# A change to a kernel

A Trainium2 kernel in Tile. Each change is traced through the code before it is run; then its result is given, and at the end why.

## The inputs

From the reference program:

~~~python
D_MODEL = 1024
BATCH = 1
SEQ = 256
DEPTH = 2
N_A_LAYERS = (DEPTH + 1) // 2
N_B_LAYERS = DEPTH - N_A_LAYERS
HEAD_DIM = 64
MEM_HEADS = 4
MEM_WIDTH = MEM_HEADS * HEAD_DIM
PRIMARY_WIDTH = D_MODEL - MEM_WIDTH
B_HEADS = PRIMARY_WIDTH // HEAD_DIM
CONV_CH = PRIMARY_WIDTH
CONV_WIDTH = 31
D_FF = 256 * ((8 * D_MODEL // 3 + 255) // 256)
MOBA_BLOCK = 256
MOBA_TOPK = 3
Q_CHUNK = 16
ROPE_THETA = 500000.0
ROPE_DIM = HEAD_DIM // 4
EPS = 1e-6
kernel_name = 'conformer_conv_moba_yoco_hybrid'
_drawn_inputs = setup_inputs
def setup_inputs(seed: int = 0) -> dict:
    key = jax.random.key(seed)
    it = iter(jax.random.split(key, 64))
    def w(shape, fan_in):
        return jax.random.normal(next(it), shape, jnp.float32) * fan_in ** -0.5
    def gain(shape):
        return 1.0 + 0.01 * jax.random.normal(next(it), shape, jnp.float32)
    def bias(shape):
        return 0.01 * jax.random.normal(next(it), shape, jnp.float32)
    x = jax.random.normal(next(it), (BATCH, SEQ, D_MODEL), jnp.float32)
    mem = jax.random.normal(next(it), (BATCH, 256, D_MODEL), jnp.float32)
    offsets = jax.random.randint(next(it), (BATCH, 1), 0, 8192, dtype=jnp.int32)
    positions = (offsets + jnp.arange(SEQ, dtype=jnp.int32)[None, :]).astype(jnp.int32)
    return {
        'x': x, 'mem': mem, 'positions': positions,
        'ffn1_norm_g': gain((DEPTH, D_MODEL)),
        'ffn1_w_gate': w((DEPTH, D_MODEL, D_FF), D_MODEL),
        'ffn1_w_up': w((DEPTH, D_MODEL, D_FF), D_MODEL),
        'ffn1_w_down': w((DEPTH, D_FF, D_MODEL), D_FF),
        'mix_norm_g': gain((DEPTH, D_MODEL)),
        'mem_norm_g': gain((DEPTH, D_MODEL)),
        'w_mem_kv': w((DEPTH, D_MODEL, 2 * MEM_WIDTH), D_MODEL),
        'mem_q_norm_g': gain((DEPTH, HEAD_DIM)),
        'mem_k_norm_g': gain((DEPTH, HEAD_DIM)),
        'w_o': w((DEPTH, PRIMARY_WIDTH + MEM_WIDTH, D_MODEL), PRIMARY_WIDTH + MEM_WIDTH),
        'ffn2_norm_g': gain((DEPTH, D_MODEL)),
        'ffn2_w_gate': w((DEPTH, D_MODEL, D_FF), D_MODEL),
        'ffn2_w_up': w((DEPTH, D_MODEL, D_FF), D_MODEL),
        'ffn2_w_down': w((DEPTH, D_FF, D_MODEL), D_FF),
        'a_w_in': w((N_A_LAYERS, D_MODEL, 2 * CONV_CH + MEM_WIDTH), D_MODEL),
        'a_dw_kernel': w((N_A_LAYERS, CONV_WIDTH, 1, CONV_CH), CONV_WIDTH),
        'a_dw_bias': bias((N_A_LAYERS, CONV_CH)),
        'a_ln_g': gain((N_A_LAYERS, CONV_CH)),
        'a_ln_b': bias((N_A_LAYERS, CONV_CH)),
        'kv_norm_g': gain((D_MODEL,)),
        'w_kv': w((D_MODEL, 2 * PRIMARY_WIDTH), D_MODEL),
        'k_norm_g': gain((HEAD_DIM,)),
        'b_w_in': w((N_B_LAYERS, D_MODEL, PRIMARY_WIDTH + MEM_WIDTH), D_MODEL),
        'b_q_norm_g': gain((N_B_LAYERS, HEAD_DIM)),
    }
def setup_inputs(seed=0):
    import zlib
    import numpy as np
    out = dict(_drawn_inputs(seed))
    spreads = {}
    factors = {'ffn1_norm_g': 8.0,
     'mix_norm_g': 8.0,
     'mem_norm_g': 8.0,
     'mem_q_norm_g': 8.0,
     'mem_k_norm_g': 8.0,
     'ffn2_norm_g': 8.0,
     'a_dw_bias': 35.936,
     'a_ln_g': 64.0,
     'a_ln_b': 64.0,
     'kv_norm_g': 34.272,
     'k_norm_g': 35.813,
     'b_q_norm_g': 38.359}
    for name, (base, spread) in spreads.items():
        noise = np.random.default_rng([zlib.crc32(name.encode()), seed]).standard_normal(out[name].shape)
        drawn = base * np.exp(spread * noise) if base else spread * noise
        out[name] = __import__('jax').numpy.asarray(drawn.astype(out[name].dtype))
    for name, factor in factors.items():
        out[name] = (out[name] * factor).astype(out[name].dtype)
    return out
~~~

## The kernel

This version passes the check below.

~~~python
from contextlib import ExitStack
import numpy as np
import concourse.bass as bass
import concourse.tile as tile
from concourse import mybir
from concourse._compat import with_exitstack
F32 = mybir.dt.float32
F32R = mybir.dt.float32r
BF16 = mybir.dt.bfloat16
I32 = mybir.dt.int32
AF = mybir.ActivationFunctionType
ALU = mybir.AluOpType
AX = mybir.AxisListType
P = 128
DM = 1024
KD = DM // P
SEQ = 256
NT = SEQ // P
DFF = 2816
KF = DFF // P
HD = 64
MEM_HEADS = 4
MW = MEM_HEADS * HD
PW = DM - MW
BH = PW // HD
NPAIR = BH // 2
CC = PW // P
TAPS = 31
PAD = TAPS - 1
ROT = 16
HALF = ROT // 2
EPS = 1e-6
SCALE = HD ** -0.5
CH = 2048
HC = 1024
NEG = -1e30
SPLIT_CHUNKS = 2
DVE_TAPS = (12, 31, 0, 31, 16, 4)
POOL_TAPS = (19, 0, 31, 0, 15, 0)
PE_TAPS = TAPS - DVE_TAPS[-1] - POOL_TAPS[-1]
MEM_AT = 9
LO_POOL = 4
Q_AT = 6
INV_FREQ = [float.fromhex(h) for h in (
    "0x1.0000000000000p+0", "0x1.8d27600000000p-3", "0x1.3411900000000p-5", "0x1.ddee9e0000000p-8",
    "0x1.72ba420000000p-10", "0x1.1f91f00000000p-12", "0x1.be21880000000p-15", "0x1.5a0f4e0000000p-17")]
TWO_PI = 6.283185307179586
PI_1 = 6.28125
PI_2 = 0.0019340515136718750
PI_3 = TWO_PI - PI_1 - PI_2
ROUND = 12582912.0
V_FFN1, V_MIX, V_MEM, V_FFN2, V_KV = 0, 16, 32, 48, 64
V_TAP = 72
V_CB = V_TAP + CC * TAPS
V_LG = V_CB + CC
V_LB = V_LG + CC
NV = V_LB + CC
TAP_PE = V_TAP + CC * TAPS - PE_TAPS
G_MQ, G_MK, G_K, G_Q = 0, 2, 4, 5
NG = 6
C_ID, C_MASK, C_FREQ = 0, P, 2 * P
NCONST = 2 * P + HALF
@with_exitstack
def tile_kernel(ctx: ExitStack, tc: tile.TileContext, w, xT, memT, pos, vec, hg, const, out):
    nc = tc.nc
    cp = ctx.enter_context(tc.tile_pool(name="cp", bufs=1))
    wp = ctx.enter_context(tc.tile_pool(name="wp", bufs=3))
    yp = ctx.enter_context(tc.tile_pool(name="yp", bufs=2))
    tp = ctx.enter_context(tc.tile_pool(name="tp", bufs=2))
    ps = ctx.enter_context(tc.tile_pool(name="ps", bufs=2, space=bass.MemoryType.PSUM))
    cst = cp.tile([P, NCONST], F32, name="cst")
    vt = cp.tile([P, NV], F32, name="vt")
    gt = cp.tile([P, NG * HD], F32, name="gt")
    pt = cp.tile([P, NT], I32, name="pt")
    x = cp.tile([P, KD, SEQ], F32, name="x")
    mT = cp.tile([P, KD, SEQ], F32, name="mT", tag="t8k")
    ident = cst[:, C_ID:C_ID + P]
    onec = cp.tile([P, 1], F32, name="onec")
    nc.vector.memset(onec, 1.0 / DM)
    warm = cp.tile([P, 1], F32, name="warm")
    nc.scalar.activation(warm, onec, AF.Silu)
    nc.scalar.dma_start(vt[:, :V_TAP], vec[:, :V_TAP])
    raw0 = wp.tile([P, CH], F32, name="raw0", tag="raw", bufs=3)
    nc.sync.dma_start(x[:, :2], xT[:, :2])
    nc.sync.dma_start(raw0[:, :HC // 2], w[0][:, :HC // 2])
    nc.sync.dma_start(x[:, 2:4], xT[:, 2:4])
    nc.sync.dma_start(raw0[:, HC // 2:HC], w[0][:, HC // 2:HC])
    nc.sync.dma_start(x[:, 4:6], xT[:, 4:6])
    nc.sync.dma_start(x[:, 6:], xT[:, 6:])
    nc.sync.dma_start(raw0[:, HC:], w[0][:, HC:])
    onel = cp.tile([P, 1], F32, name="onel")
    nc.vector.memset(onel, 1.0 / PW)
    onem = cp.tile([P, P], F32, name="onem")
    nc.vector.memset(onem, 1.0 / PW)
    mhalf = cp.tile([P, 16], F32, name="mhalf")
    nc.vector.memset(mhalf, -0.5)
    state = {"chunk": 0, "half": 0, "raw": None, "order": False, "last": None}
    def behind(i, other):
        tc.add_manual_dep(i.ins, other.ins.name,
                          mybir.DependencyInfo(mybir.DependencyClass.NoSync, mybir.DependencyReason.DATA),
                          reason="issue order")
    def in_order(i):
        if state["order"] and state["last"] is not None:
            behind(i, state["last"])
        state["last"] = i
    def tables(func):
        behind(nc.scalar.activation(warm, onec, func), state["func"])
    def mmul(*a, **k):
        i = nc.tensor.matmul(*a, **k)
        in_order(i)
        return i
    def transp(*a, **k):
        in_order(nc.tensor.transpose(*a, **k))
    def load_chunk(n):
        if n == 0:
            return raw0
        raw = wp.tile([P, CH], F32, name=f"raw{n}", tag="raw", bufs=3)
        if n < 3:
            nc.sync.dma_start(raw[:, :HC], w[n][:, :HC])
            state["sync"] = nc.sync.dma_start(raw[:, HC:], w[n][:, HC:])
        else:
            state["sync"] = nc.sync.dma_start(raw, w[n])
        return raw
    def raw_chunk():
        assert state["half"] == 0
        state["chunk"] += 1
        return load_chunk(state["chunk"] - 1)
    def half_chunk(lo_after=None):
        n, h = state["chunk"], state["half"]
        if h == 0:
            state["raw"] = load_chunk(n)
        raw = state["raw"][:, h * HC:(h + 1) * HC]
        wh = wp.tile([P, HC], F32R, name=f"wh{n}_{h}", tag="wh", bufs=4)
        wl = wp.tile([P, HC], F32R, name=f"wl{n}_{h}", tag="wl", bufs=4)
        q = HC // 2 if n == 0 and h == 0 else HC
        for c in range(0, HC, q):
            s = slice(c, c + q)
            state["act"] = nc.scalar.activation(wh[:, s], raw[:, s], AF.Copy)
            if lo_after is None:
                state["dve"] = nc.vector.tensor_tensor(wl[:, s], raw[:, s], wh[:, s].bitcast(F32), op=ALU.subtract)
        if lo_after is None:
            pass
        else:
            behind(nc.gpsimd.tensor_tensor(wl, raw, wh.bitcast(F32), op=ALU.subtract), lo_after)
        state["chunk"], state["half"] = (n, 1) if h == 0 else (n + 1, 0)
        return wh, wl
    def tiles_of(n_half, n_lo=0, lo_after=None):
        for n in range(n_half):
            wh, wl = half_chunk(lo_after if n < n_lo else None)
            for i in range(8):
                yield wh[:, i * P:(i + 1) * P], wl[:, i * P:(i + 1) * P]
    def mm3(o, wt, yh, yl, k, first, last):
        h, l = wt
        mmul(o, h, yh[:, k], start=first, stop=False)
        mmul(o, h, yl[:, k], start=False, stop=False)
        mmul(o, l, yh[:, k], start=False, stop=last)
    def mm_group(o, y):
        for k, wt in enumerate(tiles_of(1)):
            mm3(o[:, :SEQ], wt, y[0], y[1], k, k == 0, k == KD - 1)
    def mm3_tok(o, wh, wl, yh, yl, t, k, n, first, last):
        s = slice(t * P, (t + 1) * P)
        c = slice(k % 4 * n, (k % 4 + 1) * n)
        mmul(o, yh[:, k, s], wh[:, c], start=first, stop=False)
        mmul(o, yh[:, k, s], wl[:, c], start=False, stop=False)
        mmul(o, yl[:, k, s], wh[:, c], start=False, stop=last)
    def psum(name, tag="mm", bufs=4):
        return ps.tile([P, 512], F32, name=name, tag=tag, bufs=bufs)
    def y_tiles(name):
        return (yp.tile([P, KD, SEQ], F32R, name=name + "h", tag="yh"),
                yp.tile([P, KD, SEQ], F32R, name=name + "l", tag="yl"))
    def y_both(name):
        return y_tiles(name) + (yp.tile([P, KD, SEQ], F32, name=name + "w", tag="yl"),)
    def scaled_split(y, src, k, g, on_dve=False):
        if len(y) == 3:
            yh, yl, yw = y
            nc.scalar.activation(yw[:, k], src, AF.Copy, scale=vt[:, g + k:g + k + 1])
            nc.scalar.activation(yh[:, k], yw[:, k], AF.Copy)
            nc.vector.tensor_tensor(yl[:, k], yw[:, k], yh[:, k].bitcast(F32), op=ALU.subtract)
            return
        yh, yl = y
        if on_dve:
            nc.vector.tensor_scalar(yh[:, k], src, vt[:, g + k:g + k + 1], None, op0=ALU.mult)
        else:
            nc.scalar.activation(yh[:, k], src, AF.Copy, scale=vt[:, g + k:g + k + 1])
        nc.vector.scalar_tensor_tensor(yl[:, k], src, vt[:, g + k:g + k + 1], yh[:, k].bitcast(F32),
                                       op0=ALU.mult, op1=ALU.subtract)
    def square_sum(name, acc, src, first):
        if first:
            nc.scalar.activation(acc, src, AF.Square)
        else:
            sq = tp.tile([P, SEQ], F32, name=name, tag="sq")
            nc.scalar.activation(sq, src, AF.Square)
            nc.gpsimd.tensor_tensor(acc, acc, sq, op=ALU.add)
    def rstd_cols(name, acc):
        pr = psum(name + "p", "aux", 2)
        for i in range(NT):
            mmul(pr[:, i:i + 1], acc[:, i * P:(i + 1) * P], onec, start=True, stop=True)
        v = tp.tile([P, NT], F32, name=name + "v", tag="rv")
        nc.vector.tensor_scalar(v, pr[:, :NT], EPS, None, op0=ALU.add)
        state["stat"] = state["last"]
        r = tp.tile([P, NT], F32, name=name, tag="rc", bufs=3)
        nc.gpsimd.tensor_tensor(r, v, mhalf[:, :NT], op=ALU.pow)
        return r
    def bcast_rows(name, r):
        pb = psum(name + "p", "aux", 2)
        for i in range(NT):
            transp(pb[:, i * P:(i + 1) * P], r[:, i:i + 1].to_broadcast([P, P]), ident)
        state["rows"] = state["last"]
        rb = tp.tile([P, SEQ], F32, name=name, tag="rb")
        nc.vector.tensor_copy(rb, pb[:, :SEQ])
        return rb
    def norm_stats(name, acc):
        r = rstd_cols(name + "r", acc)
        return r, bcast_rows(name + "b", r)
    def new_acc(name):
        return tp.tile([P, SEQ], F32, name=name, tag="acc")
    def ffn(name, y, acc, nexts, store=False, both=False, hook=None, after=None):
        yh, yl = y
        hh = cp.tile([P, KF, SEQ], F32R, name=name + "hh", tag="hh")
        hl = cp.tile([P, KF, SEQ], F32R, name=name + "hl", tag="hl")
        rb, first = None, acc is None
        for j in range(KF):
            if hook and j > 1:
                with tc.issue_after(state["act"].ins), tc.issue_after(state["dve"].ins), \
                        tc.issue_after(state["sync"].ins):
                    hook(j)
            pg, pu = psum(f"{name}g{j}"), psum(f"{name}u{j}")
            for o in (pg, pu):
                if first and j == 1:
                    with tc.issue_after(state["stat" if o is pg else "rows"].ins):
                        mm_group(o, y)
                else:
                    mm_group(o, y)
                if acc is None:
                    acc = new_acc(name + "acc0")
                    with tc.issue_after(state["act"].ins):
                        nc.scalar.dma_start(cst, const)
                        for k in range(KD):
                            square_sum(f"{name}q0{k}", acc, x[:, k], k == 0)
            if rb is None:
                _, rb = norm_stats(name + "n", acc)
            g = tp.tile([P, SEQ], F32, name=f"{name}gs{j}", tag="g")
            nc.vector.tensor_tensor(g, pg[:, :SEQ], rb, op=ALU.mult)
            s = tp.tile([P, SEQ], F32, name=f"{name}s{j}", tag="s")
            state["func"] = nc.scalar.activation(s, g, AF.Silu)
            h = tp.tile([P, SEQ], F32, name=f"{name}h{j}", tag="h")
            nc.vector.tensor_tensor(h, pu[:, :SEQ], s, op=ALU.mult)
            nc.scalar.activation(hh[:, j], h, AF.Copy)
            nc.vector.tensor_tensor(hl[:, j], h, hh[:, j].bitcast(F32), op=ALU.subtract)
        if after:
            tables(after)
        ys = [(y_both if both else y_tiles)(f"{name}y{i}") for i in range(len(nexts))]
        acc = new_acc(name + "acc")
        it = tiles_of(KD * KF // 8)
        for m in range(KD):
            po = psum(f"{name}o{m}")
            for k in range(KF):
                mm3(po[:, :SEQ], next(it), hh, hl, k, k == 0, k == KF - 1)
            d = tp.tile([P, SEQ], F32, name=f"{name}d{m}", tag="g")
            nc.vector.scalar_tensor_tensor(d, po[:, :SEQ], 0.5, rb, op0=ALU.mult, op1=ALU.mult)
            nc.vector.tensor_tensor(x[:, m], d, x[:, m], op=ALU.add)
            if store:
                nc.sync.dma_start(out[m], x[:, m])
                continue
            for yy, g in zip(ys, nexts):
                scaled_split(yy, x[:, m], m, g)
            square_sum(f"{name}q{m}", acc, x[:, m], m == 0)
        return ys, acc
    def heads_norm(name, t, n):
        sq = tp.tile([P, MW], F32, name=name + "q", tag="sq")
        nc.scalar.activation(sq[:, :n * HD], t, AF.Square)
        ms = tp.tile([P, 4], F32, name=name + "m", tag="ms")
        nc.vector.tensor_reduce(ms[:, :n], sq[:, :n * HD].rearrange("p (h d) -> p h d", d=HD), axis=AX.X, op=ALU.add)
        return ms
    def rope(name, q3, t):
        n = q3.shape[1]
        a = tp.tile([P, 4, ROT], F32, name=name + "a", tag="ra")
        b = tp.tile([P, 4, ROT], F32, name=name + "b", tag="rbb")
        nc.vector.tensor_tensor(a[:, :n], q3[:, :, :ROT], cosT[:, t, None, :].to_broadcast([P, n, ROT]), op=ALU.mult)
        nc.vector.tensor_tensor(b[:, :n, :HALF], q3[:, :, HALF:ROT],
                                sinT[:, t, None, :HALF].to_broadcast([P, n, HALF]), op=ALU.mult)
        nc.vector.tensor_tensor(b[:, :n, HALF:], q3[:, :, :HALF],
                                sinT[:, t, None, HALF:].to_broadcast([P, n, HALF]), op=ALU.mult)
        nc.vector.tensor_tensor(q3[:, :, :ROT], a[:, :n], b[:, :n], op=ALU.add)
    def gain_b(g, n):
        return gt[:, None, g * HD:(g + 1) * HD].to_broadcast([P, n, HD])
    def to_heads_T(name, src, dst, pair0, t):
        pp = psum(name, "aux", 2)
        for i in range(2):
            transp(pp[:, i * P:(i + 1) * P], src[:, i * P:(i + 1) * P], ident)
        nc.scalar.activation(dst[:, pair0:pair0 + 2, t * P:(t + 1) * P],
                             pp[:, :2 * P].rearrange("p (a b) -> p a b", a=2), AF.Copy)
    def proj_tok(name, y, use):
        os_ = [psum(f"{name}{t}") for t in range(NT)]
        if len(y) == 3:
            raw = raw_chunk()
            for k in range(KD):
                for t in range(NT):
                    mmul(os_[t][:, :MW], y[2][:, k, t * P:(t + 1) * P], raw[:, k * MW:(k + 1) * MW],
                                     start=k == 0, stop=k == KD - 1)
            for t in range(NT):
                use(t, os_[t][:, :MW])
            return
        yh, yl = y[:2]
        for k in range(KD):
            if k % 4 == 0:
                wh, wl = half_chunk()
            for t in range(NT):
                mm3_tok(os_[t][:, :MW], wh, wl, yh, yl, t, k, MW, k == 0, k == KD - 1)
        for t in range(NT):
            use(t, os_[t][:, :MW])
    def keys(name, y, r, g, dst, pair0, rot):
        def use(t, o):
            tt = tp.tile([P, MW], F32, name=f"{name}t{t}", tag="tok")
            nc.scalar.activation(tt, o, AF.Copy, scale=r[:, t:t + 1])
            ms = heads_norm(f"{name}s{t}", tt, 4)
            v = tp.tile([P, 4], F32, name=f"{name}v{t}", tag="hv")
            nc.vector.tensor_scalar(v, ms, 1.0 / HD, EPS, op0=ALU.mult, op1=ALU.add)
            rk = tp.tile([P, 4], F32, name=f"{name}r{t}", tag="hr")
            nc.gpsimd.tensor_tensor(rk, v, mhalf[:, :4], op=ALU.pow)
            t3 = tt.rearrange("p (h d) -> p h d", d=HD)
            nc.vector.tensor_tensor(t3, t3, rk[:, :, None].to_broadcast([P, 4, HD]), op=ALU.mult)
            nc.gpsimd.tensor_tensor(t3, t3, gain_b(g, 4), op=ALU.mult)
            if rot:
                rope(f"{name}o{t}", t3, t)
            to_heads_T(f"{name}p{t}", tt, dst, pair0, t)
        proj_tok(name + "k", y, use)
    def values(name, y, r, dst, col0):
        def use(t, o):
            nc.scalar.activation(dst[:, t, col0:col0 + MW], o, AF.Copy, scale=r[:, t:t + 1])
        proj_tok(name + "v", y, use)
    def queries(name, y, r, g, dst, pair0, cdst, head0, rot, defer=None):
        def use(t, o):
            ms = heads_norm(f"{name}s{t}", o, 4)
            qg = tp.tile([P, MW], F32, name=f"{name}t{t}", tag="tok")
            q3 = qg.rearrange("p (h d) -> p h d", d=HD)
            nc.vector.tensor_tensor(q3, o.rearrange("p (h d) -> p h d", d=HD), gain_b(g, 4), op=ALU.mult)
            r2 = tp.tile([P, 1], F32, name=f"{name}r2{t}", tag="r2")
            nc.vector.tensor_scalar(r2, r[:, t:t + 1], r[:, t:t + 1], 1.0 / HD, op0=ALU.mult, op1=ALU.mult)
            v = tp.tile([P, 4], F32, name=f"{name}v{t}", tag="hv")
            nc.vector.tensor_scalar(v, ms, r2, EPS, op0=ALU.mult, op1=ALU.add)
            rq = tp.tile([P, 4], F32, name=f"{name}r{t}", tag="hr")
            nc.gpsimd.tensor_tensor(rq, v, mhalf[:, :4], op=ALU.pow)
            nc.vector.tensor_scalar(cdst[:, head0:head0 + 4, t], rq, r[:, t:t + 1], SCALE, op0=ALU.mult, op1=ALU.mult)
            if rot:
                rope(f"{name}o{t}", q3, t)
            def turn():
                to_heads_T(f"{name}p{t}", qg, dst, pair0, t)
            if defer is None:
                turn()
            else:
                defer.append(turn)
        proj_tok(name + "q", y, use)
    def attend_pair(name, qT, cq, head0, kT, v, vcol0, pair, cat, kc, causal):
        po = {}
        def steps(e):
            hs = slice(e * HD, (e + 1) * HD)
            h = head0 + e
            S = psum(f"{name}s{e}", "sc", 2)
            if causal:
                spans = ((0, P), (P, 3 * P))
                width = 3 * P
            else:
                spans = ((0, SEQ), (SEQ, 2 * SEQ))
                width = 2 * SEQ
            for t, (lo, hi) in enumerate(spans):
                mmul(S[:, lo:hi], qT[hs, pair, t * P:(t + 1) * P], kT[hs, pair, :hi - lo],
                     start=True, stop=not causal)
                if causal:
                    mmul(S[:, hi - P:hi], identb, maskb, start=False, stop=True)
            mx = tp.tile([P, NT], F32, name=f"{name}m{e}", tag="mx")
            if causal:
                for t, (lo, hi) in enumerate(spans):
                    nc.vector.tensor_reduce(mx[:, t:t + 1], S[:, lo:hi], axis=AX.X, op=ALU.max)
            else:
                nc.vector.tensor_reduce(mx, S.rearrange("p (t k) -> p t k", t=NT), axis=AX.X, op=ALU.max)
            nb = tp.tile([P, NT], F32, name=f"{name}n{e}", tag="nb")
            nc.vector.scalar_tensor_tensor(nb, mx, -1.0, cq[:, h, :], op0=ALU.mult, op1=ALU.mult)
            pr = tp.tile([P, 512], F32, name=f"{name}p{e}", tag="pr")
            sm = tp.tile([P, NT], F32, name=f"{name}u{e}", tag="sm")
            for t, (lo, hi) in enumerate(spans):
                state["func"] = nc.scalar.activation(pr[:, lo:hi], S[:, lo:hi], AF.Exp, bias=nb[:, t:t + 1],
                                     scale=cq[:, h, t:t + 1], accum_out=sm[:, t:t + 1])
            rs = tp.tile([P, NT], F32, name=f"{name}rs{e}", tag="rs")
            nc.vector.reciprocal(rs, sm)
            for t, (lo, hi) in enumerate(spans):
                nc.vector.tensor_scalar(pr[:, lo:hi], pr[:, lo:hi], rs[:, t:t + 1], None, op0=ALU.mult)
            yield
            pp = psum(f"{name}pp{e}", "aux", 2)
            if causal:
                blocks = ((0, 0), (P, P), (2 * P, 2 * P))
            else:
                blocks = ((0, 0), (P, 2 * P), (2 * P, P), (3 * P, 3 * P))
            for src, dst in blocks:
                transp(pp[:, dst:dst + P], pr[:, src:src + P], ident)
            pT = tp.tile([P, 512], F32, name=f"{name}t{e}", tag="pT")
            if e:
                nc.vector.tensor_copy(pT[:, :width], pp[:, :width])
            else:
                nc.scalar.activation(pT[:, :width], pp[:, :width], AF.Copy)
            yield
            if e == 0:
                po[0] = psum(name + "o")
            o = po[0]
            vc = slice(vcol0 + e * HD, vcol0 + (e + 1) * HD)
            mmul(o[hs, :SEQ], v[:, 0, vc], pT[:, :SEQ], start=True, stop=False)
            if causal:
                mmul(o[hs, P:SEQ], v[:, 1, vc], pT[:, SEQ:SEQ + P], start=False, stop=True)
            else:
                mmul(o[hs, :SEQ], v[:, 1, vc], pT[:, SEQ:], start=False, stop=True)
            if e == 1:
                ch, cl = cat
                nc.scalar.activation(ch[:, kc], o[:, :SEQ], AF.Copy)
                nc.vector.tensor_tensor(cl[:, kc], o[:, :SEQ], ch[:, kc].bitcast(F32), op=ALU.subtract)
            yield
        return steps(0), steps(1)
    def run(pair):
        for st in pair:
            for _ in st:
                pass
    def mem_prep(layer):
        y = y_tiles(f"my{layer}")
        for k in range(KD):
            scaled_split(y, mT[:, k], k, V_MEM + layer * KD)
        return y
    def mem_kv(layer, y, rm):
        kT = cp.tile([P, 2, SEQ], F32, name=f"mk{layer}", tag="mk")
        v = cp.tile([P, NT, MW], F32, name=f"mv{layer}", tag="mv")
        keys(f"mk{layer}", y, rm, G_MK + layer, kT, 0, False)
        values(f"mv{layer}", y, rm, v, 0)
        return kT, v
    def out_proj(name, cat, g, *lo):
        pos = [psum(f"{name}o{i}") for i in range(KD // 2)]
        o = [pos[m // 2][:, m % 2 * SEQ:(m % 2 + 1) * SEQ] for m in range(KD)]
        it = tiles_of(KD, *lo)
        first = {}
        def mm(m, k, last):
            (h, l), (yh, yl) = next(it), cat
            i = mmul(o[m], h, yh[:, k], start=m % 2 == 0 and k == CC, stop=False, skip_group_check=True)
            if k == CC:
                first[m] = i
                if m % 2:
                    behind(i, first[m - 1])
            mmul(o[m], h, yl[:, k], start=False, stop=False, skip_group_check=True)
            mmul(o[m], l, yh[:, k], start=False, stop=last, skip_group_check=True)
        for m in range(KD):
            for k in range(CC, KD):
                mm(m, k, False)
        yield
        ys = y_tiles(name + "y")
        acc = new_acc(name + "acc")
        for m in range(KD):
            for k in range(CC):
                mm(m, k, k == CC - 1)
            nc.vector.tensor_tensor(x[:, m], o[m], x[:, m], op=ALU.add)
            scaled_split(ys, x[:, m], m, g)
            square_sum(f"{name}q{m}", acc, x[:, m], m == 0)
        yield ys, acc
    y = y_tiles("y0")
    for k in range(KD):
        scaled_split(y, x[:, k], k, V_FFN1, k % 2 == 1)
    kv0 = []
    def prepare(j):
        if j == MEM_AT:
            my = mem_prep(0)
            kv0.extend(mem_kv(0, my, rm))
        if j >= 10:
            for i in range((j - 10) * 4, min((j - 9) * 4, PE_TAPS)):
                nc.scalar.activation(diag[:, i], ident, AF.Copy, scale=vt[:, TAP_PE + i:TAP_PE + i + 1])
        if j != 5:
            return
        nc.sync.dma_start(vt[:, V_TAP:], vec[:, V_TAP:])
        nc.sync.dma_start(pt, pos)
        nc.sync.dma_start(gt, hg)
        nc.sync.dma_start(mT, memT)
        nc.vector.tensor_copy(identb, ident)
        nc.vector.tensor_copy(maskb, cst[:, C_MASK:C_MASK + P])
        posf = cp.tile([P, NT], F32, name="posf")
        nc.vector.tensor_copy(posf, pt)
        ang = cp.tile([P, NT, HALF], F32, name="ang")
        for i in range(NT):
            nc.vector.tensor_scalar(ang[:, i], cst[:, C_FREQ:C_FREQ + HALF], posf[:, i:i + 1], None, op0=ALU.mult)
        for shift, dst in ((0.25, cosT), (0.0, sinT)):
            kk = tp.tile([P, NT, HALF], F32, name="kk", tag="kk")
            nc.vector.tensor_scalar(kk, ang, 1.0 / TWO_PI, shift, op0=ALU.mult, op1=ALU.add)
            nc.vector.tensor_scalar(kk, kk, ROUND, ROUND, op0=ALU.add, op1=ALU.subtract)
            rr = tp.tile([P, NT, HALF], F32, name="rr", tag="rr")
            nc.vector.scalar_tensor_tensor(rr, kk, -PI_1, ang, op0=ALU.mult, op1=ALU.add)
            nc.vector.scalar_tensor_tensor(rr, kk, -PI_2, rr, op0=ALU.mult, op1=ALU.add)
            nc.vector.scalar_tensor_tensor(rr, kk, -PI_3, rr, op0=ALU.mult, op1=ALU.add)
            if shift:
                nc.vector.tensor_scalar(rr, rr, TWO_PI / 4, None, op0=ALU.add)
            nc.vector.tensor_scalar(rr, rr, 3.1415925, -3.1415925, op0=ALU.min, op1=ALU.max)
            nc.scalar.activation(dst[:, :, HALF:], rr, AF.Sin)
            if shift:
                nc.vector.tensor_copy(dst[:, :, :HALF], dst[:, :, HALF:])
            else:
                nc.vector.tensor_scalar(dst[:, :, :HALF], dst[:, :, HALF:], -1.0, None, op0=ALU.mult)
        macc = tp.tile([P, SEQ], F32, name="macc", tag="macc", bufs=1)
        for k in range(KD):
            square_sum(f"mq{k}", macc, mT[:, k], k == 0)
        nc.vector.tensor_copy(rm, rstd_cols("rm_", macc))
    identb = cp.tile([P, P], BF16, name="identb")
    maskb = cp.tile([P, P], BF16, name="maskb")
    cosT = cp.tile([P, NT, ROT], F32, name="cosT")
    sinT = cp.tile([P, NT, ROT], F32, name="sinT")
    rm = cp.tile([P, NT], F32, name="rm")
    diag = cp.tile([P, PE_TAPS, P], F32, name="diag", tag="kv")
    (y,), acc = ffn("a", y, None, (V_MIX,), both=True, hook=prepare, after=AF.Sigmoid)
    hp = cp.tile([P, CC, PAD + SEQ], F32, name="hp", tag="hh")
    cv = cp.tile([P, CC, SEQ], F32, name="cv", tag="hl")
    nc.gpsimd.memset(hp[:, :, :PAD], 0.0)
    acc_p = [psum("cvp0", "aux", 2), psum("cvp1", "sc", 2)]
    last = psum("cvp2")
    tap = [[vt[:, V_TAP + c * TAPS + i:V_TAP + c * TAPS + i + 1] for i in range(TAPS)] for c in range(CC)]
    bias = [vt[:, V_CB + c:V_CB + c + 1] for c in range(CC)]
    rr = {}
    def whole_group(o, raw, i, ks):
        for k in ks:
            mmul(o[:, :SEQ], raw[:, (i * KD + k) * P:(i * KD + k + 1) * P], y[2][:, k], start=k == 0, stop=k == KD - 1)
    def glu_in(c):
        pa, pg = psum(f"ca{c}"), psum(f"cg{c}")
        if c == 0:
            mm_group(pa, y)
            state["order"] = True
            r = rstd_cols("cnr", acc)
            it = enumerate(tiles_of(1))
            for k, wt in it:
                mm3(pg[:, :SEQ], wt, y[0], y[1], k, k == 0, k == KD - 1)
                if k == 4:
                    rr["b"] = bcast_rows("cnb", r)
            rr["r"] = r
        elif c < SPLIT_CHUNKS:
            mm_group(pa, y)
            mm_group(pg, y)
        else:
            raw = raw_chunk()
            whole_group(pa, raw, 0, range(KD))
            whole_group(pg, raw, 1, range(KD))
        with tc.high_priority():
            g = tp.tile([P, SEQ], F32, name=f"cgs{c}", tag="g")
            nc.vector.tensor_tensor(g, pg[:, :SEQ], rr["b"], op=ALU.mult)
            s = tp.tile([P, SEQ], F32, name=f"cs{c}", tag="s")
            state["func"] = nc.scalar.activation(s, g, AF.Sigmoid)
            a = tp.tile([P, SEQ], F32, name=f"cas{c}", tag="h")
            nc.vector.tensor_tensor(a, pa[:, :SEQ], rr["b"], op=ALU.mult)
            nc.vector.tensor_tensor(hp[:, c, PAD:], a, s, op=ALU.mult)
    def win(c, i):
        return hp[:, c, i:i + SEQ]
    def conv(c):
        nd, np_ = DVE_TAPS[c], POOL_TAPS[c]
        bi = bias[c]
        if np_:
            nc.scalar.activation(cv[:, c], win(c, nd), AF.Identity, scale=tap[c][nd], bias=bias[c])
            for i in range(nd + 1, nd + np_):
                q = tp.tile([P, SEQ], F32, name=f"cq{c}_{i}", tag="cvq")
                nc.scalar.activation(q, win(c, i), AF.Copy, scale=tap[c][i])
                state["pool"] = nc.gpsimd.tensor_tensor(cv[:, c], cv[:, c], q, op=ALU.add)
            bi = None
        if nd:
            o = last[:, :SEQ] if c == CC - 1 else acc_p[c == 1][:, (c == 3) * SEQ:((c == 3) + 1) * SEQ]
            for i in range(nd):
                end = i == nd - 1 and bi is not None and c < CC - 1
                if i == 0 and c < CC - 1:
                    nc.vector.tensor_scalar(o, win(c, 0), tap[c][0], bi, op0=ALU.mult,
                                            op1=ALU.bypass if bi is None else ALU.add)
                else:
                    nc.vector.scalar_tensor_tensor(cv[:, c] if end else o, win(c, i), tap[c][i], o,
                                                   op0=ALU.mult, op1=ALU.add)
            if c == CC - 1:
                nc.scalar.activation(cv[:, c], o, AF.Identity, bias=bias[c])
            elif bi is None:
                nc.vector.tensor_tensor(cv[:, c], o, cv[:, c], op=ALU.add)
    qT = cp.tile([P, 2, SEQ], F32, name="q0T", tag="q0T")
    cq = cp.tile([P, MEM_HEADS, NT], F32, name="cq0", tag="cq")
    kT, v = kv0
    for c in range(CC):
        glu_in(c)
        if c < CC - 1:
            conv(c)
    tables(AF.Exp)
    taps5 = iter(range(PE_TAPS))
    def last_conv(n):
        for _, i in zip(range(n), taps5):
            mmul(last[:, :SEQ], diag[:, i], win(CC - 1, DVE_TAPS[-1] + i), start=i == 0, stop=i == PE_TAPS - 1)
    turns = []
    queries("mq0", y, rr["r"], G_MQ, qT, 0, cq, 0, False, turns)
    cat = y_tiles("cat0")
    heads = [st for pr_ in range(2)
             for st in attend_pair(f"am0{pr_}", qT, cq, 2 * pr_, kT, v, pr_ * P, pr_, cat, CC + pr_, False)]
    last_conv(12)
    for turn in turns:
        turn()
    last_conv(TAPS)
    with tc.high_priority():
        conv(CC - 1)
    next(heads[0])
    next(heads[1])
    pm = psum("lnm", "aux", 2)
    for c in range(CC):
        mmul(pm[:, :SEQ], onem, cv[:, c], start=c == 0, stop=c == CC - 1)
    with tc.high_priority():
        mean = tp.tile([P, SEQ], F32, name="mean", tag="mean", bufs=1)
        nc.vector.tensor_copy(mean, pm[:, :SEQ])
        sqs = []
        for c in range(CC):
            nc.vector.tensor_tensor(cv[:, c], cv[:, c], mean, op=ALU.subtract)
            sq = tp.tile([P, SEQ], F32, name=f"lq{c}", tag="lq", bufs=3)
            nc.scalar.activation(sq, cv[:, c], AF.Square)
            sqs.append(sq)
    next(heads[0])
    next(heads[2])
    next(heads[0])
    next(heads[1])
    next(heads[3])
    next(heads[1])
    with tc.high_priority():
        pv = psum("lnv", "aux", 2)
        for c in range(CC):
            for i in range(NT):
                mmul(pv[:, i:i + 1], sqs[c][:, i * P:(i + 1) * P], onel, start=c == 0 and i == 0,
                     stop=c == CC - 1, skip_group_check=True)
        vc = tp.tile([P, NT], F32, name="lnvc", tag="rv")
        nc.vector.tensor_scalar(vc, pv[:, :NT], EPS, None, op0=ALU.add)
        rl = tp.tile([P, NT], F32, name="lnr", tag="rc", bufs=3)
        nc.gpsimd.tensor_tensor(rl, vc, mhalf[:, :NT], op=ALU.pow)
    next(heads[2])
    next(heads[2])
    rlb = bcast_rows("lnb", rl)
    tables(AF.Silu)
    for c in range(CC):
        z = tp.tile([P, SEQ], F32, name=f"lz{c}", tag="g")
        nc.vector.tensor_tensor(z, cv[:, c], rlb, op=ALU.mult)
        p_ = tp.tile([P, SEQ], F32, name=f"lp{c}", tag="s")
        nc.scalar.activation(p_, z, AF.Silu, scale=vt[:, V_LG + c:V_LG + c + 1], bias=vt[:, V_LB + c:V_LB + c + 1])
        nc.scalar.activation(cat[0][:, c], p_, AF.Copy)
        nc.vector.tensor_tensor(cat[1][:, c], p_, cat[0][:, c].bitcast(F32), op=ALU.subtract)
    next(heads[3])
    next(heads[3])
    oproj = out_proj("oa", cat, V_FFN2, LO_POOL, state["pool"])
    next(oproj)
    state["order"] = False
    y, acc = next(oproj)
    (ykv, y), acc = ffn("b", y, acc, (V_KV, V_FFN1 + KD))
    rkv = rstd_cols("rkv", acc)
    kvs = cp.tile([P, 2 * NPAIR * SEQ], F32, name="kvs", tag="kv")
    kTs = kvs[:, :NPAIR * SEQ].rearrange("p (a s) -> p a s", a=NPAIR)
    vs = kvs[:, NPAIR * SEQ:].rearrange("p (t c) -> p t c", t=NT)
    for i in range(3):
        keys(f"sk{i}", ykv, rkv, G_K, kTs, 2 * i, True)
    for i in range(3):
        values(f"sv{i}", ykv, rkv, vs, i * MW)
    kv1 = []
    def prepare1(j):
        if j == MEM_AT:
            my = mem_prep(1)
            kv1.extend(mem_kv(1, my, rm))
    (y,), acc = ffn("c", y, acc, (V_MIX + KD,), hook=prepare1, after=AF.Exp)
    r = rstd_cols("rq", acc)
    qT = cp.tile([P, KD, SEQ], F32, name="q1T", tag="t8k")
    cq = cp.tile([P, BH + MEM_HEADS, NT], F32, name="cq1", tag="cq1")
    queries("mq1", y, r, G_MQ + 1, qT, NPAIR, cq, BH, False)
    for i in range(3):
        queries(f"bq{i}", y, r, G_Q, qT, 2 * i, cq, 4 * i, True)
    kT, v = kv1
    cat = y_tiles("cat1")
    mq = qT[:, NPAIR:]
    for pr_ in range(2):
        run(attend_pair(f"am1{pr_}", mq, cq, BH + 2 * pr_, kT, v, pr_ * P, pr_, cat, CC + pr_, False))
    for pr_ in range(NPAIR):
        run(attend_pair(f"ab{pr_}", qT, cq, 2 * pr_, kTs, vs, pr_ * P, pr_, cat, pr_, True))
    tables(AF.Silu)
    oproj = out_proj("ob", cat, V_FFN2 + KD)
    next(oproj)
    y, acc = next(oproj)
    ffn("d", y, acc, (), store=True)
    assert state["chunk"] * CH * P == w.shape[0] * CH * P, state
def _pack_weights(np_, d):
    parts = []
    def a_tiles(m, ks, ncol):
        return m.reshape(ks, P, ncol, P).transpose(1, 2, 0, 3)
    def chunks(t):
        t = t.reshape(P, -1, CH)
        parts.append(t.transpose(1, 0, 2))
    def pair(m0, m1, n):
        a, b = a_tiles(m0, KD, n), a_tiles(m1, KD, n)
        chunks(np_.stack([a, b], axis=2))
    def cols(m):
        n = m.shape[1] // MW
        chunks(m.reshape(KD, P, n, MW).transpose(1, 2, 0, 3))
    def out_w(m):
        t = a_tiles(m, KD, KD)
        chunks(t[:, :, CC:])
        chunks(t[:, :, :CC])
    def ffn_kv(which, layer, memory):
        pair(d[f"{which}_w_gate"][layer], d[f"{which}_w_up"][layer], KF)
        if memory:
            up = parts.pop()
            cols(d["w_mem_kv"][layer])
            kv = parts.pop()
            parts.append(np_.concatenate([up[:MEM_AT], kv, up[MEM_AT:]], axis=0))
        chunks(a_tiles(d[f"{which}_w_down"][layer], KF, KD))
    ffn_kv("ffn1", 0, True)
    w_in = d["a_w_in"][0]
    pair(w_in[:, :PW], w_in[:, PW:2 * PW], CC)
    up = parts.pop()
    cols(w_in[:, 2 * PW:])
    q = parts.pop()
    parts.append(np_.concatenate([up[:Q_AT], q, up[Q_AT:]], axis=0))
    out_w(d["w_o"][0])
    ffn_kv("ffn2", 0, False)
    cols(d["w_kv"])
    ffn_kv("ffn1", 1, True)
    b_in = d["b_w_in"][0]
    cols(np_.concatenate([b_in[:, PW:], b_in[:, :PW]], axis=1))
    out_w(d["w_o"][1])
    ffn_kv("ffn2", 1, False)
    return np_.ascontiguousarray(np_.concatenate(parts, axis=0))
def _pack_vectors(np_, d):
    def c(v):
        return v.reshape(-1, P).T
    parts = []
    for n in ("ffn1_norm_g", "mix_norm_g", "mem_norm_g", "ffn2_norm_g"):
        parts += [c(d[n][0]), c(d[n][1])]
    parts.append(c(d["kv_norm_g"]))
    taps = d["a_dw_kernel"][0, :, 0, :]
    parts.append(taps.reshape(TAPS, CC, P).transpose(2, 1, 0).reshape(P, CC * TAPS))
    parts += [c(d["a_dw_bias"][0]), c(d["a_ln_g"][0]), c(d["a_ln_b"][0])]
    return np_.ascontiguousarray(np_.concatenate(parts, axis=1))
def _constants(np_):
    c = np_.zeros((P, NCONST), np_.float32)
    c[:, C_ID:C_ID + P] = np_.eye(P, dtype=np_.float32)
    q, k = np_.arange(P)[:, None], np_.arange(P)[None, :]
    c[:, C_MASK:C_MASK + P] = np_.where(k <= q, 0.0, NEG)
    c[:, C_FREQ:] = np_.asarray(INV_FREQ, np_.float32)[None, :]
    return c
def kernel(**inputs):
    import concourse.bacc as bacc
    from concourse.bass_utils import run_bass_kernel_spmd
    d = {k: np.asarray(v) for k, v in inputs.items()}
    def tr(a):
        return np.ascontiguousarray(a[0].T.reshape(KD, P, SEQ).transpose(1, 0, 2))
    hg = np.concatenate([d["mem_q_norm_g"][0], d["mem_q_norm_g"][1], d["mem_k_norm_g"][0], d["mem_k_norm_g"][1],
                         d["k_norm_g"], d["b_q_norm_g"][0]])
    arrays = {
        "w": _pack_weights(np, d),
        "xT": tr(d["x"]),
        "memT": tr(d["mem"]),
        "pos": np.ascontiguousarray(d["positions"].reshape(NT, P).T),
        "vec": _pack_vectors(np, d),
        "hg": np.ascontiguousarray(np.broadcast_to(hg[None, :], (P, NG * HD))),
        "const": _constants(np),
    }
    nc = bacc.Bacc("TRN2", target_bir_lowering=False, num_devices=1)
    args = [nc.dram_tensor(f"in_{n}", a.shape, mybir.dt.from_np(a.dtype), kind="ExternalInput").ap()
            for n, a in arrays.items()]
    out = nc.dram_tensor("out", (KD, P, SEQ), F32, kind="ExternalOutput").ap()
    with tile.TileContext(nc, schedule_with_timeline_sim=True) as tc:
        tile_kernel(tc, *args, out)
    r = run_bass_kernel_spmd(nc, [{f"in_{n}": a for n, a in arrays.items()}], core_ids=[0])
    got = r.results[0]["out"]
    return np.ascontiguousarray(got.reshape(DM, SEQ).T)[None]
~~~

## The check

Each version is built for the chip and then run in the instruction-level simulator with its race detector on. The run must end, and the outputs must be finite and agree with the reference within bounds. A version can fail by a data race, a semaphore race, a deadlock, NaN or inf, wrong values, a read of memory that it has not written, or a refusal by the build. The simulator fills memory that was never written with NaN and refuses most reads of bytes that still belong to an earlier tile. Tile gives a tile its slot at its first write; tiles of one tag take their slots in the order in which the code first writes them, while other ready work may be reordered; a deadlock over slots is found when the kernel is built. The race detector takes semaphore waits and drains, with what follows from them, as order. Queue order serves between TensorE's matmuls and transposes, except in the row-tile case below; on another engine it does not order a compute instruction's write after an earlier compute instruction's read, whatever the distance. It also counts as data races, when nothing orders them, two engines on one PSUM bank and 32-partition quadrant, reads included; two matmuls from different row tiles of one tiling mode into one bank and quadrant; and two Pool instructions in which different Q7 cores both read or both write the same 16 partitions, the cores being counted from each operand's start partition. A wait on an engine's compute instruction covers its earlier compute instructions. Most reads of SBUF or PSUM bytes last written under another tensor's name are refused, padding included.

## Change 1, to the kernel above

~~~diff
--- before.py
+++ after.py
@@ -35,8 +35,8 @@
 HC = 1024
 NEG = -1e30
 SPLIT_CHUNKS = 2
-DVE_TAPS = (12, 31, 0, 31, 16, 4)
-POOL_TAPS = (19, 0, 31, 0, 15, 0)
+DVE_TAPS = (14, 31, 0, 31, 19, 0)
+POOL_TAPS = (17, 0, 31, 0, 12, 0)
 PE_TAPS = TAPS - DVE_TAPS[-1] - POOL_TAPS[-1]
 MEM_AT = 9
 LO_POOL = 4
@@ -443,10 +443,10 @@
                     behind(i, first[m - 1])
             mmul(o[m], h, yl[:, k], start=False, stop=False, skip_group_check=True)
             mmul(o[m], l, yh[:, k], start=False, stop=last, skip_group_check=True)
-        for m in range(KD):
-            for k in range(CC, KD):
+        for k in range(CC, KD):
+            for m in range(KD):
                 mm(m, k, False)
-        yield
+            yield
         ys = y_tiles(name + "y")
         acc = new_acc(name + "acc")
         for m in range(KD):
@@ -567,9 +567,7 @@
                 else:
                     nc.vector.scalar_tensor_tensor(cv[:, c] if end else o, win(c, i), tap[c][i], o,
                                                    op0=ALU.mult, op1=ALU.add)
-            if c == CC - 1:
-                nc.scalar.activation(cv[:, c], o, AF.Identity, bias=bias[c])
-            elif bi is None:
+            if c < CC - 1 and bi is None:
                 nc.vector.tensor_tensor(cv[:, c], o, cv[:, c], op=ALU.add)
     qT = cp.tile([P, 2, SEQ], F32, name="q0T", tag="q0T")
     cq = cp.tile([P, MEM_HEADS, NT], F32, name="cq0", tag="cq")
@@ -588,12 +586,13 @@
     cat = y_tiles("cat0")
     heads = [st for pr_ in range(2)
              for st in attend_pair(f"am0{pr_}", qT, cq, 2 * pr_, kT, v, pr_ * P, pr_, cat, CC + pr_, False)]
-    last_conv(12)
+    last_conv(22)
     for turn in turns:
         turn()
     last_conv(TAPS)
     with tc.high_priority():
         conv(CC - 1)
+        nc.scalar.activation(cv[:, CC - 1], last[:, :SEQ], AF.Identity, bias=bias[CC - 1])
     next(heads[0])
     next(heads[1])
     pm = psum("lnm", "aux", 2)
@@ -605,29 +604,34 @@
         sqs = []
         for c in range(CC):
             nc.vector.tensor_tensor(cv[:, c], cv[:, c], mean, op=ALU.subtract)
-            sq = tp.tile([P, SEQ], F32, name=f"lq{c}", tag="lq", bufs=3)
+            sq = hp[:, c, PAD:]
             nc.scalar.activation(sq, cv[:, c], AF.Square)
             sqs.append(sq)
+    oproj = out_proj("oa", cat, V_FFN2, LO_POOL, state["pool"])
+    pv = psum("lnv", "aux", 2)
+    def sums(cs):
+        for c in cs:
+            for i in range(NT):
+                mmul(pv[:, i:i + 1], sqs[c][:, i * P:(i + 1) * P], onel, start=c == 0 and i == 0,
+                     stop=c == CC - 1, skip_group_check=True)
     next(heads[0])
     next(heads[2])
     next(heads[0])
     next(heads[1])
+    sums((0, 1))
     next(heads[3])
+    sums((2, 3))
     next(heads[1])
+    sums((4, 5))
     with tc.high_priority():
-        pv = psum("lnv", "aux", 2)
-        for c in range(CC):
-            for i in range(NT):
-                mmul(pv[:, i:i + 1], sqs[c][:, i * P:(i + 1) * P], onel, start=c == 0 and i == 0,
-                     stop=c == CC - 1, skip_group_check=True)
         vc = tp.tile([P, NT], F32, name="lnvc", tag="rv")
         nc.vector.tensor_scalar(vc, pv[:, :NT], EPS, None, op0=ALU.add)
         rl = tp.tile([P, NT], F32, name="lnr", tag="rc", bufs=3)
         nc.gpsimd.tensor_tensor(rl, vc, mhalf[:, :NT], op=ALU.pow)
-    next(heads[2])
-    next(heads[2])
-    rlb = bcast_rows("lnb", rl)
+    next(oproj)
     tables(AF.Silu)
+    with tc.high_priority():
+        rlb = bcast_rows("lnb", rl)
     for c in range(CC):
         z = tp.tile([P, SEQ], F32, name=f"lz{c}", tag="g")
         nc.vector.tensor_tensor(z, cv[:, c], rlb, op=ALU.mult)
@@ -635,9 +639,10 @@
         nc.scalar.activation(p_, z, AF.Silu, scale=vt[:, V_LG + c:V_LG + c + 1], bias=vt[:, V_LB + c:V_LB + c + 1])
         nc.scalar.activation(cat[0][:, c], p_, AF.Copy)
         nc.vector.tensor_tensor(cat[1][:, c], p_, cat[0][:, c].bitcast(F32), op=ALU.subtract)
+    next(heads[2])
     next(heads[3])
+    next(heads[2])
     next(heads[3])
-    oproj = out_proj("oa", cat, V_FFN2, LO_POOL, state["pool"])
     next(oproj)
     state["order"] = False
     y, acc = next(oproj)
@@ -672,6 +677,7 @@
     tables(AF.Silu)
     oproj = out_proj("ob", cat, V_FFN2 + KD)
     next(oproj)
+    next(oproj)
     y, acc = next(oproj)
     ffn("d", y, acc, (), store=True)
     assert state["chunk"] * CH * P == w.shape[0] * CH * P, state
@@ -690,7 +696,7 @@
         chunks(m.reshape(KD, P, n, MW).transpose(1, 2, 0, 3))
     def out_w(m):
         t = a_tiles(m, KD, KD)
-        chunks(t[:, :, CC:])
+        chunks(t[:, :, CC:].transpose(0, 2, 1, 3))
         chunks(t[:, :, :CC])
     def ffn_kv(which, layer, memory):
         pair(d[f"{which}_w_gate"][layer], d[f"{which}_w_up"][layer], KF)
~~~

### Trace

**Step 1. The hunks.**
- `DVE_TAPS`/`POOL_TAPS`: per-channel tap counts change, so `PE_TAPS`, `TAP_PE` and the shape of `diag` change.
- `out_proj`: the first loop is now k outside and m inside, with a `yield` after each k.
- `conv`: the bias activation for c == 5 leaves the function.
- `last_conv(12)` becomes `last_conv(22)`, and the bias activation moves after `conv(CC - 1)`, reading `last` (PSUM tag "mm").
- `sq` becomes `hp[:, c, PAD:]`; tag "lq" disappears.
- `oproj` is created earlier; `pv` (tag "aux") and its matmuls are spread out through `sums`.
- One `next(oproj)` now comes before the last steps of heads[2] and heads[3]; `rlb` follows `tables` at high priority.
- The tail order is heads[2], heads[3], heads[2], heads[3], `next(oproj)`, `next(oproj)`.
- Layer 1 gets one more `next(oproj)`.
- `out_w` transposes its first part.

**Step 2. Tap counts.** The sums are 14+17, 31+0, 0+31, 31+0, 19+12, and for c=5 0+0 with `PE_TAPS` = 31. Each gives 31. `TAP_PE` = 72 + 186 - 31 = 227, which is V_TAP + 5·31, tap 0 of channel 5. `diag` is filled from j=10 in fours: j=10 gives 0..3, j=13 gives 12..15, and j=17 gives 28..30. All 31 are written before use. `win(CC - 1, 0 + i)` spans 0..30+256 = 286 columns, exactly PAD + SEQ.

**Step 3. Space.** `diag` grows from 27·512 = 13824 to 15872 bytes in tag "kv", where `kvs` takes 12288. That adds 2048 bytes, and dropping "lq" frees 3·1024. The net is smaller.

**Step 4. conv for c=5.** With nd = 0 and np_ = 0 both branches are skipped, so nothing is written to `cv[:, 5]` there. The moved line `nc.scalar.activation(cv[:, CC - 1], last[:, :SEQ], AF.Identity, bias=...)` writes it before `pm` reads it. `last` is written by 31 matmuls, start at i=0 and stop at i=30; 22 come first and the other 9 come from `last_conv(TAPS)`, since `zip(range(n), taps5)` draws from range first. When `range(22)` runs out, no tap has been taken and lost. For c=2, nd = 0 makes the ScalarE line start at `win(2, 0)`, as before.

**Step 5. sq inside hp.** Does a square overwrite a window still needed? `cv[:, c]` minus mean depends on `pm`, which needs all six `cv` channels, and these need every conv read, PE taps on hp channel 5 included. The data chain therefore puts the overwrite after the reads, and Tile tracks the same tile's accesses in any case. The reader is `sqs[c][:, i*P:(i+1)*P]`, [128,128] F32, as the matmul took before. The bytes are written by `activation(sq, ...)` under the name hp. "hh" is next reused by ffn "b", after `pv`.

**Step 6. Weight order.** `a_tiles` gives (P, 8 m, 8 k, P). `[:, :, CC:]` is (P,8,2,P), and after the transpose (P,2,8,P): k=6 with m 0..7, then k=7 with m 0..7. One chunk holds 16 tiles, so each half holds one k. The loop `for k in range(CC, KD): for m in range(KD)` matches in both layers. At k == CC, m=0 starts bank 0 and m=1 is placed behind it; the other pairs are alike. k=7 adds. Values are consistent.

**Step 7. Yields.** The generator now yields at k=6, at k=7, and then `ys, acc`. Layer 0 calls next three times: the early one, the one after the heads, and `y, acc = next(oproj)`. Layer 1 also calls it three times. Chunk counts agree, because nothing draws a weight between the early next and the second.

**Step 8. aux and sc slots.** Tag "aux" is written in this order: pm, am00pp0, am00pp1, pv, lnbp, am01pp0, am01pp1. Two slots: pm frees after the `mean` copy, pp0 and pp1 after their pT copies, and pv after `vc`. `pv` is first written in `sums((0, 1))`, after the transposes of heads[1], and nothing between there and `sums((4, 5))` takes aux. lnbp takes the other slot, am01pp0 takes pv's, and am01pp1 takes lnbp's after the `rb` copy. No circle. In `pv`, start only at c=0, i=0 clears the bank's bits; the second column then overwrites on a clear bit, and all later ones add.

**Step 9. mm slots, with the early `next(oproj)`.** This tag has `bufs=4`. The early call runs `pos = [psum(f"{name}o{i}") for i in range(KD // 2)]`, four tiles of tag "mm", then k=6 for m=0..7. `o[0], o[1]` lie in pos[0], `o[2], o[3]` in pos[1], and `o[6], o[7]` in pos[3]. After the call all four have been written and need slots. Earlier holders release normally: `last` after the bias activation, and am00o after the two cat[...][6] evacuations. k=6 reads `cat` channel 6, which the third step of heads[1] writes before the call. So the early call itself can be placed, with all four mm slots held by pos[0..3].

What takes "mm" next? The tail runs the second steps of heads[2] and heads[3] (aux only), then the third step of heads[2]: `if e == 0: po[0] = psum(name + "o")`, default tag "mm", tile am01o. Its first write is `mmul(o[hs, :SEQ], v[:, 0, vc], pT[:, :SEQ], start=True, ...)`. That is a fifth tile against four slots. `po` is one dict per `attend_pair`, so the bank of am00o is not reused under its own name.

When does any pos tile release? Its only reader is `nc.vector.tensor_tensor(x[:, m], o[m], x[:, m], op=ALU.add)` in the last part of `out_proj`. pos[0] needs this for m=0 and m=1. Each comes after `o[m]` has had its k=7 matmuls, which read `yh[:, 7]` and `yl[:, 7]`. Those are written by `nc.scalar.activation(ch[:, kc], o[:, :SEQ], AF.Copy)` and the subtraction with kc = CC + 1, reading am01o.

The circle: the am01o write waits for a release of pos[0]; pos[0] waits for the add on m=0/1; the add waits for k=7; k=7 waits for cat channel 7; channel 7 waits for the am01o write.

**Step 10. Could another order escape?** If am01o got a slot before one pos tile, the circle would open. Tiles of one tag are first written in code order, and the code writes pos[0..3] first. In addition `state["order"]` is still True, so `in_order` chains every TensorE instruction behind the previous one, and the k=6 matmuls precede the am01o write. `high_priority` does not cover that part. The old code had heads[3] finished before `out_proj` took its banks. No escape.

**Step 11. Layer 1.** Both memory pairs and all six causal pairs finish before the first `next(oproj)` of "ob", so its four banks are taken after every `po`. The circle is in layer 0 alone.

**Step 12. Weighing.** Taps, packing, reuse of hp, and aux slots all close. One fault remains: five mm tiles live at once where four slots exist, with the fifth tile's data needed before any of the four can be freed. It holds on every schedule, and it should be met while the kernel is built, before any value is computed. The forecast is a deadlock over the PSUM slots of tag "mm".

Verdict before the run: it deadlocks (chance of passing: 2 in 100).

### Result

The version deadlocked.

~~~text
DeadlockException: Deadlock detected!
Tile raw47_3817 (needed by I-3818, InstDMACopy from kernel.py::122) is waiting for a slot of tag 'raw' of pool 'wp' (bufs=3); all of that tag's slots are held by raw44_3581, raw45_3657, raw46_3737.
Tile am01o_3475 (needed by I-3476, InstMatmult from kernel.py::109) is waiting for a slot of tag 'mm' of pool 'ps' (bufs=4); all of that tag's slots are held by oao0_3385, oao1_3386, oao2_3387, oao3_3388.
Tile wh44_1_3623 (needed by I-3625, InstActivation from kernel.py::138) is waiting for a slot of tag 'wh' of pool 'wp' (bufs=4); all of that tag's slots are held by wh42_1_3482, wh43_0_3515, wh43_1_3547, wh44_0_3583.
If the tiles on a line above must be live at the same time, raise bufs= for their tag or give some of them another tag.
  line 764, in kernel: with tile.TileContext(nc, schedule_with_timeline_sim=True) as tc:
~~~

## Trying a fix

Step 9 found it: am01o_3475 is the fifth "mm" tile, and oao0_3385 to oao3_3388 hold all four slots. The lines for raw47_3817 and wh44_1_3623 are followers. "sc" is idle once S of heads[3] is read, so am01o can go there and the early `next(oproj)` stays.

~~~diff
--- before.py
+++ after.py
@@ -352,5 +352,5 @@
                 defer.append(turn)
         proj_tok(name + "q", y, use)
-    def attend_pair(name, qT, cq, head0, kT, v, vcol0, pair, cat, kc, causal):
+    def attend_pair(name, qT, cq, head0, kT, v, vcol0, pair, cat, kc, causal, obank=("mm", 4)):
         po = {}
         def steps(e):
@@ -401,5 +401,5 @@
             yield
             if e == 0:
-                po[0] = psum(name + "o")
+                po[0] = psum(name + "o", *obank)
             o = po[0]
             vc = slice(vcol0 + e * HD, vcol0 + (e + 1) * HD)
@@ -586,5 +586,6 @@
     cat = y_tiles("cat0")
     heads = [st for pr_ in range(2)
-             for st in attend_pair(f"am0{pr_}", qT, cq, 2 * pr_, kT, v, pr_ * P, pr_, cat, CC + pr_, False)]
+             for st in attend_pair(f"am0{pr_}", qT, cq, 2 * pr_, kT, v, pr_ * P, pr_, cat, CC + pr_, False,
+                                   (("mm", 4), ("sc", 2))[pr_])]
     last_conv(22)
     for turn in turns:
~~~

am01o now waits only for an earlier score tile, whose maximum and exponentials need nothing from `out_proj`. Its evacuation fills cat channel 7, the k=7 matmuls run, and the pos tiles release after their adds. PSUM stays at 4 + 2 + 2 banks, and layer 1 keeps its tags. The tail's two pT, two pr and the aux slots fit. What remains is a fault in the tail that the deadlock hid, such as the reordered accumulation, but its counts and start flags agree. Chance of passing: 90 in 100.

The patched version passed the check.

The pass confirms that moving am01o out of "mm" opens the circle, and that no hidden fault in the tail fails the check; the patched version was not run on a chip. It cures the fault. The early `next(oproj)`, the k-outer weight order and the spread `sums` all stay. What it gives up is one "sc" slot, held by am01o until its evacuation. Layer 1 needs no such move, since it finishes its pairs before "ob" begins.

## Why change 1 failed

The rule that decides the case is one of the slot allocator and is settled: tiles of one tag are first written in code order, and a slot is held until its tile's last access, here the read by the add on `x[:, m]`. A tile that feeds the work which must free the holders therefore cannot queue behind them in their tag when they fill all of its slots. Before the change every step of heads[3] came ahead of `out_proj`, so the last attention tile of layer 0 was evacuated before the four projection banks were taken.

On a chip. The build stops while the instructions are being ordered, so no program exists and nothing reaches a chip.

The trace in hindsight. Step 9 decided it by counting a fifth "mm" tile whose data the four holders need, and step 10 closed the escape by code order; both hold. Recounted: `diag` is 31·512 = 15872 bytes against 13824, dropping "lq" frees 3072, one chunk holds 16 tiles, and layer 0 calls `next(oproj)` three times. The message shows no wait in "aux", as step 8 found. Steps 2, 4, 5 and 6 concern values and hazards that the failing build never reached; the patched version keeps those lines and passed. The trace did not foresee the 'wh' and 'raw' waits, which are gone with the circle.

To carry over. When a generator's accumulation groups are opened earlier, count the PSUM tiles of that tag already written and not yet released at the yield, and check that the slots left are enough for the tiles still to be written in the tag that feed the matmuls which must close them.
